# A change to a kernel

A Trainium2 kernel in raw Bass. Each change is traced through the code before it is run; then its result is given, and at the end why.

## The inputs

From the reference program:

~~~python
D_MODEL = 1024
BATCH = 1
SEQ = 256
DEPTH = 2
N_EVEN = (DEPTH + 1) // 2
N_ODD = DEPTH // 2
EPS = 1e-6
GDN_HEADS = D_MODEL // 256
GDN_DK = 128
GDN_DV = 128
GDN_CONV = 4
GDN_CHUNK = 64
SB_HEADS = D_MODEL // 128
SB_DH = 64
SB_BLOCK = 128
RET_HEADS = D_MODEL // 256
RET_DK = 256
RET_DV = 512
RET_CHUNK = 128
ROPE_BASE = 10000.0
FFN_HIDDEN = ((8 * D_MODEL // 3 + 255) // 256) * 256
GDN_QK = GDN_HEADS * GDN_DK
GDN_VW = GDN_HEADS * GDN_DV
SB_W = SB_HEADS * SB_DH
HYB_SPLITS = (GDN_QK, GDN_QK, GDN_VW, GDN_VW, GDN_HEADS, GDN_HEADS, SB_W, SB_W, SB_W)
HYB_IN = sum(HYB_SPLITS)
CONV_CH = 2 * GDN_QK + GDN_VW
MIX_W = GDN_VW + SB_W
RET_QK = RET_HEADS * RET_DK
RET_VW = RET_HEADS * RET_DV
RET_SPLITS = (RET_QK, RET_QK, RET_VW, RET_VW)
RET_IN = sum(RET_SPLITS)
MIX_WIDTH = D_MODEL
LRU_WIDTH = MIX_WIDTH // 2
LRU_BLOCKS = 8
LRU_BLOCK_DIM = LRU_WIDTH // LRU_BLOCKS
CONV_WIDTH = 4
LRU_C = 8.0
N_HEADS = 8
HEAD_DIM = (MIX_WIDTH - LRU_WIDTH) // N_HEADS
def setup_inputs(seed=0):
    out = dict(first_inputs(seed))
    for name, value in second_inputs(seed + 1).items():
        if name != "x":
            out[name + "_2"] = value
    return out
def setup_inputs(seed=0):
    import zlib
    import numpy as np
    out = dict(_drawn_inputs(seed))
    spreads = {}
    factors = {'sb_q_norm': 4.908,
     'sb_k_norm': 5.047,
     'lru_ba_2': 24.877,
     'lru_bx_2': 8.0,
     'cmp_pos_k_2': 33.556,
     'cmpk_b1_2': 50.342,
     'cmpk_b2_2': 64.0,
     'cmp_pos_v_2': 4.536,
     'cmpv_b1_2': 6.725,
     'cmpv_b2_2': 4.46,
     'gn_lru_g_2': 5.456,
     'gn_nsa_g_2': 5.116}
    for name, (base, spread) in spreads.items():
        noise = np.random.default_rng([zlib.crc32(name.encode()), seed]).standard_normal(out[name].shape)
        drawn = base * np.exp(spread * noise) if base else spread * noise
        out[name] = __import__('jax').numpy.asarray(drawn.astype(out[name].dtype))
    for name, factor in factors.items():
        out[name] = (out[name] * factor).astype(out[name].dtype)
    return out
~~~

## The kernel

This version passes the check below. Parts that the changes do not touch are left out, as marked.

~~~python
from contextlib import ExitStack
import numpy as np
import concourse.bass as bass
from concourse import mybir
F32 = mybir.dt.float32
F32R = mybir.dt.float32r
U32 = mybir.dt.uint32
ALU = mybir.AluOpType
AF = mybir.ActivationFunctionType
AX = mybir.AxisListType
P = 128
T = 256
D = 1024
KD = D // P
FH = 2816
FM = FH // P
EPS = 1e-6
# ... lines 18 to 23 left out
NEXP = 128
# ... lines 25 to 50 left out
class Signal:
    def __init__(self, handle):
        self.handle, self.value, self.at, self.known = handle, 0, {}, False
    def up(self, name=None):
        self.value += 1
        if name is not None:
            self.mark(name)
        return self.handle, 1
# ... lines 59 to 65 left out
    def now(self):
# ... lines 67 to 72 left out
    def then_inc(self, *a):
        return self
# ... lines 75 to 79 left out
class Weave:
# ... lines 81 to 98 left out
    def finish(self):
        while self.live:
            self.run(1)
# ... lines 102 to 132 left out
def bc(v, shape):
    return v.to_broadcast(list(shape))
def quarter(i):
    return slice(i * 128, (i + 1) * 128)
def heads4(v):
    return v.rearrange("p (h t) -> p h t", h=4)
def program(nc, dr, out):
# ... lines 140 to 143 left out
    def place(name, words, dt=F32, offset=None):
        if offset is None:
            offset = at[0]
            at[0] += 4 * words + (-4 * words) % 32
        return nc.alloc_sbuf_tensor_at(name, [P, words], dt, offset=offset)[:, :]
    o_g = at[0]
    gmem = place("gmem", 32768)
# ... lines 151 to 157 left out
    xr = place("xr", 4096, F32R).rearrange("p (s k t) -> p s k t", s=2, k=KD)
    xrf = place("xrf", 4096, F32, o_xr)
    o_x = at[0]
    xmem, ohr1 = place("xmem", 2048), place("oh_r1", 1024, F32R, o_x + 4096)
    wr = place("wr", NSPLIT * 2048, F32R).rearrange("p (i s n) -> p i s n", i=NSPLIT, s=2)
    cst0, cols = place("cst0", 512), place("cols", N_COL)
    small_v = place("small", 144)
    o_keep = at[0]
    keepm, keepr = place("keep", 1024), place("keep_r", 1024, F32R, o_keep)
# ... lines 167 to 172 stand in the diff
    gs = nc.dram_tensor("gs", [NEXP, P, 256], F32, kind="Internal").ap()
    x = xmem.rearrange("p (a n) -> p a n", a=2)
    raws = [rawm[:, i * UNIT:(i + 1) * UNIT] for i in range(NRAW)]
    ident, ones, iota, tri = (cst0[:, quarter(i)] for i in range(4))
    cact, epsc = small_v[:, 132:140], small_v[:, 140:141]
    gmat = gmem.rearrange("p (t e) -> p t e", t=T)
    def bank(i, k=1):
        return PS[:, i, :] if k == 1 else PS[:, i:i + k, :]
# ... lines 181 to 185 left out
    def row(name, a=0, n=None):
# ... lines 187 to 235 left out
    NU = len(units)
    base_v = [NU - 3 * NEXP - 43, NU - NEXP]
# ... lines 238 to 257 left out
    X = Trio("main", sem)
    N = Trio("norm", sem)
# ... lines 260 to 262 left out
    A = Trio("ada", sem)
    R = Trio("ret", sem)
    S = Trio("nsa", sem)
    L = Trio("lru", sem)
    Q = Trio("route", sem)
    Z = Trio("spread", sem)
# ... lines 269 to 275 left out
    cmp_in, lru_in, att_in, ln1_in, sub_in, ln2_in, xs_out = (
# ... lines 277 to 332 left out
    rtmp = [rest[:, 0:256], rest[:, 256:512]]
    rob = [v[:, 512 * i:512 * i + 512] for v in (keepm, ohm, crf, rcon) for i in range(2)]
# ... lines 335 to 340 stand in the diff
    M.get(3200)
    btok, b2v = M.get(280), M.get(128)
# ... lines 343 to 369 left out
    ering, tring = [M.get(512) for _ in range(4)], [M.get(512) for _ in range(4)]
    nscr = M.get(512)
# ... lines 372 to 377 stand in the diff
    sc2 = [M.get(2048, (16, 128)) for _ in range(2)]
    keep = keepm.rearrange("p (j t) -> p j t", j=4)
    gate2 = keepr[:, 512:1024].rearrange("p (s t) -> p s t", s=2)
# ... lines 381 to 398 left out
    l2g, l2b = xrf[:, 2048:3072], ohm
# ... lines 400 to 422 left out
    def order(s):
        bg = Weave()
# ... lines 425 to 529 left out
        for st in range(3):
# ... lines 531 to 533 left out
        for st in range(12):
# ... lines 535 to 566 left out
    def retention(s, bg):
# ... lines 568 to 580 left out
        for u in range(16):
# ... lines 582 to 591 left out
            bg.run(1)
        bg.until_done(products)
        s["ret_scale"](6)
        s["ret_scale"](7)
        for k in range(16):
# ... lines 597 to 608 stand in the diff
    def mod_dst(m):
        return mod_rows[m // 2][0][:, 512 * (m % 2):512 * (m % 2) + 512]
# ... lines 611 to 618 left out
    def tensor_program(pe):
        n_unit = [0]
        drained = {}
        def claim(*banks):
            for b in banks:
                if b in drained:
                    pe.wait_ge(*drained.pop(b))
        def mm(o, pairs, first=True, final=True, skip=False):
            for i, (a, b) in enumerate(pairs):
                ins = pe.matmul(o, a, b, start=first and i == 0, stop=final and i == len(pairs) - 1,
                                skip_group_check=skip)
            return ins
# ... lines 631 to 635 left out
        def busy(b, n):
            claim(b)
            for _ in range(n):
                pe.matmul(bank(b), ident, cst0, start=True, stop=True)
# ... lines 640 to 723 left out
        def turn4(b, src, t0, sig):
            for j in range(4):
                ins = pe.transpose(bank(b)[:, quarter(j)], src[:, t0 + 128 * j:t0 + 128 * j + 128], ident)
            ins.then_inc(*sig)
# ... lines 728 to 744 left out
        def add_up(m):
# ... lines 746 to 749 left out
            drained[b] = X.dve["mod", m]
        def stick_q():
            pass
        def first_norm(g):
# ... lines 754 to 757 left out
            for a in range(2):
                pe.wait_ge(*N.dve["hyb", "h", a, g])
                b = 4 + 2 * a + g
                claim(b)
                turn4(b, hy_h[:, a, :], 512 * g, N.pe.up(("hyb", "t", a, g)))
# ... lines 763 to 780 stand in the diff
            if i == 0:
                claim(b)
            col_unit(bank(b)[:, 256 * i:256 * i + 256], xr)
# ... lines 784 to 936 left out
        def stick():
            sq, sk, sv_ = sqkv
# ... lines 939 to 1264 left out
        def mix_out(l, k):
# ... lines 1266 to 1269 left out
            elif k == 6:
                out_last(2, rows_of(xr), (6, 7), ("l1", l))
            for i in range(4):
# ... lines 1273 to 1292 stand in the diff
            drained[b] = X.act["pq", l, p]
        def scan(l):
# ... lines 1295 to 1388 left out
    def scalar_program(act):
        ahead = Ahead()
        def f(o, a, func, **k):
            return act.activation(o, a, func, **k)
        def split(step=1):
            for j in ahead.to_split(step):
                if j in whole:
                    continue
                k = place_of[j]
                act.wait_ge(raw_in[j % NRAW], 16 * (j // NRAW + 1))
                if k >= NSPLIT:
                    act.wait_ge(*W.pe[halved[k - NSPLIT]])
                hi = halves_of(j)[0]
                *first, (a, b, c) = parts_of(j)
                for a_, b_, c_ in first:
                    f(hi[:, a_:b_], raws[j % NRAW][:, a_:b_], AF.Identity, scale=c_)
                if c is None:
                    f(hi[:, a:b], raws[j % NRAW][:, a:b], AF.Copy).then_inc(*W.act.up(j))
                else:
                    f(hi[:, a:b], raws[j % NRAW][:, a:b], AF.Identity, scale=c).then_inc(*W.act.up(j))
        def done():
            return W.pe[ahead.unit]
        def root(T_, name, v):
# ... lines 1412 to 1418 left out
        def softplus(T_, name, v, tmp):
# ... lines 1420 to 1422 left out
            f(a, a, AF.Exp, scale=-1.0).then_inc(*T_.act.up((name, "exp")))
            act.wait_ge(*T_.dve[name, "w"])
            f(q, w, AF.Ln).then_inc(*T_.act.up((name, "ln")))
        def hi_of(tag, dst, a, g, b):
            act.wait_ge(*N.pe[tag, "t", a, g])
            f(dst[:, 0, 4 * g:4 * g + 4, quarter(a)], bank(b).rearrange("p (k t) -> p k t", k=4),
              AF.Copy).then_inc(*N.act.up((tag, "hi", a, g)))
# ... lines 1430 to 1434 left out
        def first_sums():
            act.wait_ge(x_in, 16)
# ... lines 1437 to 1460 stand in the diff
            if i:
                c, m = p // 2, 2 * (p % 2)
                act.wait_ge(*done())
                f(hy_cb[c][:, m:m + 2, 3:259], bank(2 + p % 2).rearrange("p (m t) -> p m t", m=2),
                  AF.Copy).then_inc(*X.act.up(("qkv", p)))
# ... lines 1466 to 1565 left out
        def stick():
            sq, sk, _ = sqkv
# ... lines 1568 to 1594 left out
            for a in range(2):
                act.wait_ge(*K.pe["o", a])
                f(oab[:, a, 512:1024], bank(2 + a), AF.Copy).then_inc(*K.act.up(("o", a)))
            yield
        def hybrid_turn(g):
            for a in range(2):
                hi_of("hyo", xr, a, g, 2 + a if g else 4 + a)
        def hybrid_out(k):
            if k in (2, 3):
                ahead.step()
            else:
# ... lines 1606 to 1611 stand in the diff
                    act.wait_ge(*A.pe[n])
                    f(ada_dst(n), bank(3 if part == 0 else 7), AF.Copy).then_inc(*A.act.up(("row", n)))
# ... lines 1614 to 1620 left out
        def ffn_in(l, m, i):
# ... lines 1622 to 1624 left out
            if i:
# ... lines 1626 to 1630 left out
                f(sg[:, m % 2], bank(FFN_BANKS[m % 3], 2)[:, :, 256:512], AF.Copy).then_inc(*X.act.up(("low", l, m)))
# ... lines 1632 to 1635 left out
        def ffn_hi(l, m):
            act.wait_ge(*X.dve["gu", l, m])
            f(hid[:, 0, m, :], sg[:, m % 2, 0, :], AF.Copy).then_inc(*X.act.up(("hid", l, m)))
        def ffn_out_(l, k):
            if k < FM - 2:
                split()
            else:
                ahead.step()
            if k < 2:
# ... lines 1645 to 1650 stand in the diff
            for hh in range(4):
                yield
                yield
        def ret_v(n, i):
            split()
            if i == 3:
                act.wait_ge(*done())
                for a in range(2):
                    f(rv[:, a, n * 512:(n + 1) * 512], bank(2 * ((n + 1) % 2) + a), AF.Copy).then_inc(*X.act.up(("rv", n, a)))
        def ret_products():
            ss = small_v[:, 0:8]
            for hh in range(4):
                for a in range(2):
# ... lines 1664 to 1666 left out
                    f(rob[2 * hh + a], bank(b), AF.Square,
                      accum_out=ss[:, 4 * a + hh:4 * a + hh + 1]).then_inc(*R.act.up(("sq", hh, a)))
# ... lines 1669 to 1682 left out
        def ret_turn(j):
            hi_of("ro", oT, j % 2, j // 2, 5 if j == 7 else 4)
        def ret_out_(k):
            if k < 14:
                split()
            else:
# ... lines 1689 to 1694 stand in the diff
                    for g in range(2):
                        hi_of("x2", xr, a, g, 4 + 2 * a + g)
                split(0)
        def mix_col(l, i):
# ... lines 1699 to 1704 left out
            for j in range(i - 3 if i == 15 else i - 1, i + 1):
                c = MIX_COLS[j]
                src = bank(j // 2 % 2)[:, 256 * (j % 2):256 * (j % 2) + 256]
                bias = col(f"bin{l}", c)
# ... lines 1709 to 1712 left out
                elif c < 12:
                    f(nqT[:, c - 8, :], src, AF.Identity, bias=qb8[:, 4 * l + c - 8:4 * l + c - 7],
                      scale=0.125).then_inc(*X.act.up(("col", l, j)))
                elif c in (12, 15):
                    f(kv[:, c // 15, :], src, AF.Identity, bias=bias).then_inc(*X.act.up(("col", l, j)))
                else:
                    for g in range(2):
                        r = slice(64 * g, 64 * g + 64)
                        f(kz[r, g, c - 13, :], src[r], AF.Identity,
                          bias=bias[r]).then_inc(*X.act.up(("col", l, j) if g else None))
# ... lines 1723 to 1726 left out
        def cmp_hidden(l):
            act.wait_ge(*S.pe["h", l])
            for i in range(2):
# ... lines 1730 to 1733 left out
                else:
                    act.wait_ge(*zeroed[l, "hv"])
                    f(hv4[:, :, :, 0:15], bc(h.unsqueeze(2), [64, 2, 4, 15]), AF.Gelu_apprx_tanh,
                      bias=col(f"b1v{l}")[r]).then_inc(*S.act.up(("h", l, 1)))
# ... lines 1738 to 1745 left out
        def lru_decay(l):
            for j, (dst, bias) in enumerate(((ra, "ba"), (ri, "bx"))):
                act.wait_ge(*L.pe["r", l, j])
                for m in range(4):
                    f(dst[:, m, :], PS[:, 4 + 2 * j + m // 2, 256 * (m % 2):256 * (m % 2) + 256], AF.Sigmoid,
                      bias=col(f"{bias}{l}", m)).then_inc(*L.act.up(("r", l, j) if m == 3 else None))
# ... lines 1752 to 1781 left out
        def att_exp(l, st):
# ... lines 1783 to 1788 left out
            for i in range(nh):
                hh = h0 + i
                f(dst[:, i, :], src[:, i, :], AF.Exp, bias=nmx[:, br, a, hh:hh + 1],
                  accum_out=smx[:, br, a, hh:hh + 1]).then_inc(*S.act.up(("e", l, st) if i == nh - 1 else None))
# ... lines 1793 to 1804 left out
        def nsa_turn(l, a):
            act.wait_ge(*S.dve["sum", l, a])
            if a == 0:
                act.wait_ge(*S.act["ss", l, 1])
            f(nscr, onsa[:, a, :], AF.Square, accum_out=rn[:, 2 + a:3 + a]).then_inc(*S.act.up(("ss", l, a)))
            hi_of(("on", l), xr, a, 1, 3 * a)
            if a == 0:
                root(S, ("on", l), rn[:, 2:4])
        def mix_half(l):
            split()
# ... lines 1815 to 1820 stand in the diff
            for a in range(2):
                v = small_v[:, 25 + 2 * a:26 + 2 * a]
# ... lines 1823 to 1831 stand in the diff
        def peer_q(l, p, i):
# ... lines 1833 to 1839 stand in the diff
                act.wait_ge(*X.pe["ps", l, p])
                for a in range(2):
                    f(sc2[a][:, 2 * p:2 * p + 2, :], bank(4 + p % 4)[:, 256 * a:256 * a + 256].rearrange(
                        "p (i k) -> p i k", i=2), AF.Copy).then_inc(*X.act.up(("ps", l, p) if a else None))
# ... lines 1844 to 1856 left out
        def spread(l, a):
            act.wait_ge(*Q.dve["keep", l, a])
            for i in range(34):
                if i < 32:
# ... lines 1861 to 1869 left out
                    f(oha[:, g, :, :], ohaf[:, g, :, :], AF.Relu, scale=-1.0,
                      bias=1.0).then_inc(*Z.act.up(("oh", l, a, i)))
# ... lines 1872 to 1879 left out
        late = []
# ... lines 1881 to 1900 left out
        def halve(l, e):
            act.wait_ge(*X.dve["w", l, e])
            if e >= 3:
                act.wait_ge(*W.pe[base_v[l] + e - 3])
            f(c_at[e % 3][:, 0, :], gel[e % 8], AF.Copy).then_inc(*X.act.up(("c", l, e)))
        def peer_v(l, e):
            if e + 2 < NEXP:
                halve(l, e + 2)
                split()
            else:
# ... lines 1911 to 1916 stand in the diff
               "gate_rows": gate_rows, "gab_rows": gab_rows, "stick_rows": stick_rows, "gdn": gdn, "stick_q": stick_q, "stick": stick, "add_up": add_up,
# ... lines 1918 to 1929 left out
    def vector_program(dve):
        ahead = Ahead()
        def ts(o, a, s1, s2, op0, op1=None):
            if op1 is None:
                return dve.tensor_scalar(o, a, s1, None, op0)
            return dve.tensor_scalar(o, a, s1, s2, op0, op1)
        def tt(o, a, b, op):
            return dve.tensor_tensor(o, a, b, op)
        def stt(o, a, s, b, op0, op1):
            return dve.scalar_tensor_tensor(out=o, in0=a, scalar=s, in1=b, op0=op0, op1=op1)
        def own(T_):
            dve.wait_ge(*T_.dve.now)
        def split(step=1):
            for j in ahead.to_split(step):
                hi, lo = halves_of(j)
                if j in whole:
                    dve.wait_ge(raw_in[j % NRAW], 16 * (j // NRAW + 1))
                    dve.wait_ge(*W.pe[halved[place_of[j] - NSPLIT]])
                    dve.tensor_copy(hi, raws[j % NRAW][:, 0:units[j][1]]).then_inc(*W.dve.up())
                    own(W)
                else:
                    dve.wait_ge(*W.act[j])
                *first, (a, b, c) = parts_of(j)
                for a_, b_, c_ in first:
                    stt(lo[:, a_:b_], raws[j % NRAW][:, a_:b_], c_, hi[:, a_:b_].bitcast(F32), ALU.mult, ALU.subtract)
                if c is None:
                    tt(lo[:, a:b], raws[j % NRAW][:, a:b], hi[:, a:b].bitcast(F32), ALU.subtract).then_inc(*W.dve.up(j))
                else:
                    stt(lo[:, a:b], raws[j % NRAW][:, a:b], c, hi[:, a:b].bitcast(F32), ALU.mult,
                        ALU.subtract).then_inc(*W.dve.up(j))
# ... lines 1960 to 1966 left out
        def root(T_, name, v, scale, eps):
# ... lines 1968 to 1987 left out
        def softplus(T_, name, v, tmp):
# ... lines 1989 to 2003 left out
            dve.reciprocal(w, w).then_inc(*T_.dve.up())
# ... lines 2005 to 2009 left out
            stt(v, v, 0.0, q, ALU.max, ALU.add).then_inc(*T_.dve.up((name, "sp")))
        def lo_of(tag, dst, a, g, b):
            d = dst[:, :, 4 * g:4 * g + 4, quarter(a)]
# ... lines 2013 to 2020 stand in the diff
                zero(hy_cb[c][:, :, 0:3], [P, 4, 3]).then_inc(*C.dve.up())
            split(0)
            for l in range(2):
                ts(lam8[:, 4 * l:4 * l + 4], col(f"lam{l}", 0, 4), -1.0, None, ALU.mult).then_inc(*L.dve.up())
                ts(qb8[:, 4 * l:4 * l + 4], col(f"bin{l}", 8, 4), 0.125, None, ALU.mult).then_inc(*L.dve.up())
            softplus(L, "lam", lam8, lamt)
            own(L)
            ts(lam8, lam8, -8.0, None, ALU.mult).then_inc(*L.dve.up("lam"))
        def first_sums():
            v, t, y = (small_v[:, i:i + 2] for i in (2, 4, 0))
            dve.wait_ge(*N.act["hyb", "sq", 1])
            ts(v, v, 1.0 / D, EPS, ALU.mult, ALU.add).then_inc(*N.dve.up())
# ... lines 2033 to 2077 left out
        def add_up(m):
            d = mod_dst(m)
            dve.wait_ge(*X.pe["added", m])
            tt(d, d, bank(mod_bank(m)), ALU.add).then_inc(*X.dve.up(("mod", m)))
        def stick_q():
            tmp = sk_aT.rearrange("p h t -> p (h t)")[:, 0:1024]
            dve.wait_ge(hyb_in, 112)
            stt(sbq, sbq, 0.125, sbk, ALU.mult, ALU.mult).then_inc(*K.dve.up())
            dve.wait_ge(*K.act["sq", 0])
            dve.tensor_reduce(small_v[:, 44:60], tmp.rearrange("p (h e) -> p h e", e=64), AX.X,
                              ALU.add).then_inc(*K.dve.up(("ss", 0)))
# ... lines 2089 to 2122 stand in the diff
                zero(re_b, [P, 2, 512]).then_inc(*A.dve.up(("zero", 1)))
            split(0)
# ... lines 2125 to 2157 left out
        def gdn():
# ... lines 2159 to 2232 left out
            ss = small_v[:, 36:44]
# ... lines 2234 to 2272 left out
        def stick():
            sq, sk, _ = sqkv
            tmp = sk_aT.rearrange("p h t -> p (h t)")[:, 0:1024].rearrange("p (a n) -> p a n", a=2)
            ss = small_v[:, 44:76]
# ... lines 2277 to 2318 left out
        def hybrid_turn(g):
# ... lines 2320 to 2325 left out
            stt(top(2), top(2), 1.0, nf0, ALU.add, ALU.mult).then_inc(*X.dve.up())
        def residual(name, gt, tmp, tag=None):
            ahead.step()
            for a in range(2):
                for n in range(2):
                    dve.wait_ge(*(done() if (a, n) == (1, 1) else X.pe["half", name, a, n]))
                    e = slice(512 * n, 512 * n + 512)
                    i = 2 * a + n
                    b = {"hyb out": 0, "ffn out": 4, "ret out": 0}[name if isinstance(name, str) else name[0]] + i
                    tt(tmp[:, a, e], bank(b), gt[:, e], ALU.mult).then_inc(*X.dve.up())
# ... lines 2336 to 2346 stand in the diff
            elif k == 2:
# ... lines 2348 to 2353 stand in the diff
                if is_scale(n):
                    if n % 2 == 0:
                        dve.wait_ge(nm1_in, 16 if part == 0 else 32)
                    d = ada_dst(n)
                    dve.wait_ge(*A.pe[n])
                    stt(d, bank(3 if part == 0 else 7), 1.0, d, ALU.add, ALU.mult).then_inc(*A.dve.up(("row", n)))
            dve.wait_ge(*A.dve["zero", part])
# ... lines 2361 to 2395 left out
        def ffn_lo(l, m):
            dve.wait_ge(*X.act["hid", l, m])
            tt(hid[:, 1, m, :], sg[:, m % 2, 0, :], hid[:, 0, m, :].bitcast(F32),
               ALU.subtract).then_inc(*X.dve.up(("hid", l, m)))
        def ffn_out_(l, k):
            if k < FM - 2:
# ... lines 2402 to 2407 stand in the diff
                dve.wait_ge(*A.act["row", 13 if l else 1])
                residual(("ffn out", l), top(3 if l == 0 else 9), ff_h, None if l else "ret")
# ... lines 2410 to 2448 left out
        def ret_root():
            ss = small_v[:, 0:8]
            dve.wait_ge(*R.act["sq", 3, 1])
            ts(ss, ss, 1.0 / 512, EPS, ALU.mult, ALU.add).then_inc(*R.dve.up())
            newton(R, "rstd", small_v[:, 16:24], ss, small_v[:, 8:16])
        def ret_scale(j):
# ... lines 2455 to 2458 left out
            stt(v, rob[j], small_v[:, 16 + 4 * a + hh:17 + 4 * a + hh], v, ALU.mult, ALU.mult).then_inc(*R.dve.up(("og", j)))
        def ret_turn(j):
            lo_of("ro", oT, j % 2, j // 2, 5 if j == 7 else 4)
        def ret_out_(k):
            if k < 14:
                split()
# ... lines 2465 to 2471 stand in the diff
                    for g in range(2):
                        lo_of("x2", xr, a, g, 4 + 2 * a + g)
# ... lines 2474 to 2479 stand in the diff
                dve.wait_ge(att_in[l], 48)
                dve.wait_ge(*done())
                for a in range(2):
                    tt(vtok[:, a, :], bank(2 + a)[:, 0:280], btok, ALU.add).then_inc(*X.dve.up(("vtok", l, a)))
        def mix_conv(l, m):
# ... lines 2485 to 2487 left out
            for j in range(4):
                s, wc = lcb[:, m, j:j + 256], col(f"conv{l}", j * 4 + m)
                if j == 0:
                    ts(d, s, wc, col(f"convb{l}", m), ALU.mult, ALU.add).then_inc(*L.dve.up())
# ... lines 2492 to 2606 left out
        def mix_sum_a(l, n):
# ... lines 2608 to 2610 left out
            for a in range(2):
                v = my[:, a, 512 * n:512 * n + 512]
                stt(v, bank(a), rn[:, a:a + 1], v, ALU.mult, ALU.add).then_inc(*X.dve.up(("out a", l, n, a)))
        def nsa_turn(l, a):
            lo_of(("on", l), xr, a, 1, 3 * a)
            if a == 0:
                dve.wait_ge(*S.act["ss", l, 0])
                root(S, ("on", l), rn[:, 2:4], 1.0 / 512, LN_EPS)
        def mix_half(l):
# ... lines 2620 to 2625 stand in the diff
        def layer_norm(tag, src, g, b_, split_):
            st = small_v[:, 0:24].rearrange("p (a s) -> p a s", a=2)
            mv = small_v[:, 24:28]
            if tag[0] == "l2":
                dve.wait_ge(ln2_in[tag[1]], 48)
            else:
                dve.wait_ge(ln1_in[tag[1]], 32)
# ... lines 2633 to 2638 stand in the diff
                    v = src[:, a, 512 * i:512 * i + 512]
                    if tag[0] == "l1":
                        stt(v, bank(2 + 2 * a + i), rn[:, 2 + a:3 + a], v, ALU.mult,
                            ALU.add).then_inc(*X.dve.up(("mix out", tag[1], 2 * a + i)))
# ... lines 2643 to 2676 stand in the diff
            dve.wait_ge(sub_in[l], 32)
            ts(rsm, i16, 0.0, None, ALU.mult).then_inc(*Q.dve.up())
# ... lines 2679 to 2810 left out
        def halve(l, e):
            dve.wait_ge(*X.act["c", l, e])
            tt(c_at[e % 3][:, 1, :], gel[e % 8], c_at[e % 3][:, 0, :].bitcast(F32),
               ALU.subtract).then_inc(*X.dve.up(("c", l, e)))
# ... lines 2815 to 2819 left out
            weigh(l, 2)
# ... lines 2821 to 2826 stand in the diff
            elif e + 1 < NEXP:
# ... lines 2828 to 2830 left out
        order({"prologue": prologue, "first_sums": first_sums, "first_norm": first_norm, "modulate": modulate, "ada_norm": ada_norm, "qkv": qkv_, "conv": conv,
# ... lines 2832 to 2844 left out
    def sync_program(sp):
        n_load = [0]
        def load():
# ... lines 2848 to 2851 left out
            if j >= NRAW:
                k = j - NRAW
                sp.wait_ge(*(X.dve["used", k] if k in added else (W.pe if k in plain else W.dve)[k]))
# ... lines 2855 to 2865 left out
        for j in range(NRAW):
# ... lines 2867 to 2873 stand in the diff
                    for e in range(4, 8):
                        reload(l, e)
                if base_v[l] < j < base_v[l] + NEXP:
                    reload(l, j - base_v[l] + 7)
            load()
        for a in range(2):
            sp.wait_ge(*N.dve[("l2", 1), "x", a])
            sp.dma_start(out[128 * a:128 * a + 128, :], x[:, a, :]).then_inc(out_sem, 16)
        sp.wait_ge(out_sem, 32)
    def pool_program(pool):
# ... lines 2884 to 2900 left out
        def aux(part):
            load(top(5 if part == 0 else 8), row("nm1" if part == 0 else "nf1"), nm1_in)
            for n in MOD_PARTS[part]:
# ... lines 2904 to 2910 left out
                for q in range(4):
                    u = 4 * n + q
                    if u - 4 * MOD_PARTS[part][0] >= NAUX:
                        pool.wait_ge(*A.dve["aux", u - NAUX])
# ... lines 2915 to 2917 left out
        pool.wait_ge(*X.dve["hyb out", 3])
        aux(0)
        pool.wait_ge(*X.dve["ffn out", 0, 3])
# ... lines 2921 to 2923 left out
        for l in range(2):
# ... lines 2925 to 2931 stand in the diff
            o = CST["cmpb"][0]
# ... lines 2933 to 2938 left out
            for g in range(2):
                pool.wait_ge(*zeroed.now)
# ... lines 2941 to 2944 left out
            for i, (src, pos) in enumerate(((0, "posk"), (1, "posv"))):
                for g in range(2):
                    r = slice(64 * g, 64 * g + 64)
                    k4 = kv[r, src, :].rearrange("p (c l) -> p l c", l=16)
                    for half in range(2):
                        pb = bc(col(f"{pos}{l}", 16 * half, 16)[r].unsqueeze(2), [64, 16, 15])
                        if i + g + half:
                            pool.wait_ge(*kin_made.now)
                        pool.tensor_tensor(kin[r, i, 16 * half:16 * half + 16, 15 * g:15 * g + 15],
                                           k4[:, :, half:half + 15], pb,
                                           ALU.add).then_inc(*kin_made.up(l if i + g + half == 3 else None))
            load(alr[:, 0:3072], const("alibi0", 3072), att_in[l])
            load(ident_r, const("ident"), att_in[l])
# ... lines 2958 to 2964 stand in the diff
            pool.wait_ge(*W.pe[base_v[l] - 1])
            pool.wait_ge(xs_out[l], 16)
            load(xrf[:, 0:2048], xs, ln2_in[l])
            load(l2g, row(f"l2g{l}"), ln2_in[l])
            load(l2b, row(f"l2b{l}"), ln2_in[l])
# ... lines 2970 to 2973 left out
        s.value, s.known = 0, True
# ... lines 2975 to 3141 left out
~~~

## The check

Each version is built for the chip and then run in the instruction-level simulator with its race detector on. The run must end, and the outputs must be finite and agree with the reference within bounds. A version can fail by a data race, a semaphore race, a deadlock, NaN or inf, wrong values, a read of memory that it has not written, or a refusal by the build. The simulator fills memory that was never written with NaN and refuses most reads of bytes that still belong to an earlier tile. The race detector takes semaphore waits and drains, with what follows from them, as order. Queue order serves between TensorE's matmuls and transposes, except in the row-tile case below; on another engine it does not order a compute instruction's write after an earlier compute instruction's read, whatever the distance. It also counts as data races, when nothing orders them, two engines on one PSUM bank and 32-partition quadrant, reads included; two matmuls from different row tiles of one tiling mode into one bank and quadrant; and two Pool instructions in which different Q7 cores both read or both write the same 16 partitions, the cores being counted from each operand's start partition. A wait on an engine's compute instruction covers its earlier compute instructions. Most reads of SBUF or PSUM bytes last written under another tensor's name are refused, padding included.

## Change 1, to the kernel above

~~~diff
--- before.py
+++ after.py
@@ -167,6 +167,7 @@
     o_oh = at[0]
     ohm, ohr0 = place("oh", 1024), place("oh_r0", 1024, F32R, o_oh)
     rawm = place("raw", NRAW * UNIT)
+    sel = place("sel", 1, F32R)
     assert at[0] <= nc.sbuf_usable_end, (at[0], nc.sbuf_usable_end)
     PS = ctx.enter_context(nc.psum_tensor("psum", [P, 8, 512], F32))
     xs = nc.dram_tensor("xs", [P, 2048], F32, kind="Internal").ap()
@@ -335,6 +336,7 @@
     rAT = rest[:, 512:2048].rearrange("p (h t) -> p h t", h=4)
     re_tmp = rest.rearrange("p (a n) -> p a n", a=2)
     aux_of = [ff_aux, re_aux]
+    mod_diag = [gmem[:, 22016 + 128 * a:22144 + 128 * a] for a in range(2)]
     FFN_BANKS = (0, 4, 6)
     bias_of, acc_of = [ff_b, re_b], [ff_acc, re_acc]
     M = Room(gmem, [(0, 32768)])
@@ -372,6 +374,7 @@
     assert M.spans[0][0] <= 32768 - 2048
     my = gmem[:, 32768 - 2048:32768].rearrange("p (a n) -> p a n", a=2)
     l1g, l1b = crf, ohm
+    ln_diag = [ering[0][:, quarter(a)] for a in range(2)]
     M = Room(gmem, [(16384, 32768)])
     skT, i16 = M.get(256, (2, 128)), M.get(16)
     pqT = gmem[:, 0:4096].rearrange("p (i t) -> p i t", i=16)
@@ -597,12 +600,19 @@
             s["ret_out"](k)
             if k < 2:
                 s["ret_turn"](6 + k)
-        bg.finish()
+            if k == 8:
+                bg.finish()
     def routing(s, l):
         yield from s["scan"](l)
         yield from s["router"](l, 0)
         yield from in_turn(s["spread"](l, 0), s["router"](l, 1))
         yield from s["spread"](l, 1)
+    turn_banks = {("ffn", 0): (4, 6), "ret": (2, 4), ("ffn", 1): (4, 6), ("l1", 0): (6, 0), ("l1", 1): (6, 0), ("l2", 0): (4, 6)}
+    def bias_of_norm(tag):
+        late = xr.rearrange("p s k t -> p (s k t)")[:, 3072:4096]
+        return late if tag[0] == "l2" else keepr
+    def turn_bank(tag, a, g):
+        return turn_banks[tag][a] + g
     norms = {"hyb": (hy_h, hy_sh, hy_aa), ("ffn", 0): (ff_h, top(1), top(2)), "ret": (re_h, top(4), top(5)),
              ("ffn", 1): (ff_h, top(7), top(8))}
     mod_rows = [(hy_sh, 0), (hy_aa, 1)] + [(top(i), 2 + i) for i in range(4)]
@@ -763,18 +773,26 @@
                 drained[b] = N.dve["hyb", "lo", a, g]
             if g:
                 fresh.append("hyb")
-        def ada_norm(tag):
-            h = norms[tag][0]
-            busy(3 if tag == "ret" else 7, 4)
-            for a in range(2):
+        def norm_turn(tag, src, diag):
+            bias = bias_of_norm(tag)
+            pe.wait_ge(*N.dve[tag, "bias"])
+            for a in range(2):
+                for k in range(KD):
+                    b = turn_bank(tag, a, k // 4)
+                    if k % 4 == 0:
+                        claim(b)
+                    mm(bank(b)[:, quarter(k % 4)], [(bias[:, quarter(k)], bc(sel, [P, P]))], True, False, True)
+            for a in range(2):
+                pe.wait_ge(*N.dve[tag, "diag", a])
                 for g in range(2):
                     pe.wait_ge(*N.dve[tag, "h", a, g])
-                    b = 4 + 2 * a + g
-                    claim(b)
-                    turn4(b, h[:, a, :], 512 * g, N.pe.up((tag, "t", a, g)))
+                    b = turn_bank(tag, a, g)
+                    for k in range(4 * g, 4 * g + 4):
+                        ins = mm(bank(b)[:, quarter(k % 4)], [(src[:, a, quarter(k)], diag[a])], False, True, True)
+                    ins.then_inc(*N.pe.up((tag, "t", a, g)))
                     drained[b] = N.dve[tag, "lo", a, g]
-                if a == 0:
-                    busy(3, 1)
+        def ada_norm(tag):
+            norm_turn(tag, norms[tag][0], mod_diag)
             fresh.append(tag)
         def qkv_(p, i):
             b = 2 + p % 2
@@ -1273,20 +1291,11 @@
                 drained[2 + i] = X.dve["mix out", l, i]
         def layer_norm(tag, src, g, b_, split):
             if split:
-                busy(7, 7)
-                for a in range(2):
-                    for g_n in range(2):
-                        pe.wait_ge(*N.dve[tag, "x half" if (a, g_n) == (1, 0) else "x", a])
-                        b = 4 + 2 * a + g_n
-                        claim(b)
-                        turn4(b, x[:, a, :], 512 * g_n, N.pe.up((tag, "t", a, g_n)))
-                        drained[b] = N.dve[tag, "lo", a, g_n]
-                    if a == 0:
-                        busy(1, 1)
+                norm_turn(tag, x, ln_diag)
         def peer_start(l):
             fresh.append(("l1", l))
         def peer_q(l, p, i):
-            b = p % 4
+            b = (p + 2) % 4
             if i == 0:
                 claim(b)
             col_unit(bank(b)[:, 256 * i:256 * i + 256], xr)
@@ -1437,24 +1446,30 @@
             for a in range(2):
                 f(hy_h[:, a, :], x[:, a, :], AF.Square,
                   accum_out=small_v[:, 2 + a:3 + a]).then_inc(*N.act.up(("hyb", "sq", a)))
+        def norm_hi(tag):
+            for a in range(2):
+                for g in range(2):
+                    hi_of(tag, xr, a, g, turn_bank(tag, a, g))
+        def norm_bias(tag, row_):
+            f(bias_of_norm(tag), row_, AF.Copy).then_inc(*N.act.up((tag, "bias")))
         def first_norm(g):
             for a in range(2):
                 hi_of("hyb", xr, a, g, 4 + 2 * a + g)
         def modulate(m, q):
             split()
         def ada_norm(tag):
-            ss = small_v[:, 0:2]
             name = {("ffn", 0): ("hyb out",), "ret": ("ffn out", 0), ("ffn", 1): ("ret out",)}[tag]
             used = {("ffn", 0): hy_tmp, "ret": ff_h, ("ffn", 1): re_tmp}[tag]
             for a in range(2):
-                act.wait_ge(*X.dve[(*name, 2 * a + 1)])
-                f(used[:, a, :], x[:, a, :], AF.Square, accum_out=ss[:, a:a + 1]).then_inc(*N.act.up((tag, "sq", a)))
-            for a in range(2):
+                for n in range(2):
+                    i, e = 2 * a + n, slice(512 * n, 512 * n + 512)
+                    act.wait_ge(*X.dve[(*name, i)])
+                    f(used[:, a, e], x[:, a, e], AF.Square,
+                      accum_out=small_v[:, i:i + 1]).then_inc(*N.act.up((tag, "sq", i)))
+                v = small_v[:, 4 + a:5 + a]
                 act.wait_ge(*N.dve[tag, "var", a])
-                f(ss[:, a:a + 1], ss[:, a:a + 1], AF.Sqrt).then_inc(*N.act.up((tag, "root", a)))
-            for a in range(2):
-                for g in range(2):
-                    hi_of(tag, xr, a, g, 4 + 2 * a + g)
+                f(v, v, AF.Sqrt, bias=epsc).then_inc(*N.act.up((tag, "root", a)))
+            norm_hi(tag)
             split(0)
         def qkv_(p, i):
             split()
@@ -1606,6 +1621,9 @@
                 split()
             if k == 0:
                 act.preload_act_table(AF.Sqrt)
+                act.wait_ge(*X.dve["mod", 6])
+                act.wait_ge(*X.dve["mod", 7])
+                norm_bias(("ffn", 0), norms["ffn", 0][1])
         def mods(part):
             def row_(n):
                 if not is_scale(n):
@@ -1645,6 +1663,9 @@
                 (ffn_gate, ffn_hi)[k](l, FM - 1)
             if k == FM - 4:
                 act.preload_act_table(AF.Sqrt)
+            if l == 0 and k == FM - 8:
+                act.wait_ge(*A.act["row", 3])
+                norm_bias("ret", norms["ret"][1])
         def ret_qk(p, i):
             split()
         def ret_scores():
@@ -1689,6 +1710,9 @@
                 ahead.step()
             if k == 8:
                 act.preload_act_table(AF.Sqrt)
+            if k == 9:
+                act.wait_ge(*A.act["row", 9])
+                norm_bias(("ffn", 1), norms["ffn", 1][1])
         def mix_start(l):
             if l == 0:
                 for a in range(2):
@@ -1815,6 +1839,8 @@
         def mix_out(l, k):
             if k == 4:
                 split()
+                act.wait_ge(ln1_in[l], 32)
+                norm_bias(("l1", l), l1b)
             elif k < 7:
                 ahead.step()
         def layer_norm(tag, src, g, b_, split_):
@@ -1823,9 +1849,7 @@
                 act.wait_ge(*N.dve[tag, "var", a])
                 f(v, v, AF.Sqrt).then_inc(*N.act.up((tag, "root", a)))
             if split_:
-                for a in range(2):
-                    for g_n in range(2):
-                        hi_of(tag, xr, a, g_n, 4 + 2 * a + g_n)
+                norm_hi(tag)
                 split(0)
         def peer_start(l):
             pass
@@ -1833,7 +1857,7 @@
             split()
             if i:
                 act.wait_ge(*done())
-                f(pqT[:, 2 * p:2 * p + 2, :], bank(p % 4).rearrange("p (m t) -> p m t", m=2),
+                f(pqT[:, 2 * p:2 * p + 2, :], bank((p + 2) % 4).rearrange("p (m t) -> p m t", m=2),
                   AF.Copy).then_inc(*X.act.up(("pq", l, p)))
         def scan(l):
             for p in range(8):
@@ -1911,6 +1935,9 @@
                 ahead.step()
             if e == NEXP - 8:
                 act.preload_act_table(AF.Sqrt)
+            if l == 0 and e == NEXP - 16:
+                act.wait_ge(ln2_in[l], 48)
+                norm_bias(("l2", l), l2b)
         def peer_end(l):
             pass
         order({"prologue": prologue, "first_sums": first_sums, "first_norm": first_norm, "modulate": modulate, "ada_norm": ada_norm, "qkv": qkv_, "conv": conv,
@@ -2013,8 +2040,19 @@
             dve.wait_ge(*N.act[tag, "hi", a, g])
             tt(d[:, 1], bank(b).rearrange("p (k t) -> p k t", k=4), d[:, 0].bitcast(F32),
                ALU.subtract).then_inc(*N.dve.up((tag, "lo", a, g)))
+        def norm_lo(tag):
+            if tag[0] == "l2":
+                own(N)
+            for a in range(2):
+                for g in range(2):
+                    lo_of(tag, xr, a, g, turn_bank(tag, a, g))
+        def norm_bias(tag, row_):
+            t = bias_of_norm(tag)[64:128]
+            dve.wait_ge(*N.act[tag, "bias"])
+            tt(t, row_[64:128], t.bitcast(F32), ALU.subtract).then_inc(*N.dve.up((tag, "bias")))
         def prologue():
             dve.wait_ge(start_in, 16)
+            tt(sel, ident[:, 0:1], ident[:, 64:65], ALU.add).then_inc(*N.dve.up())
             dve.wait_ge(col_in, 16)
             ts(epsc, ones[:, 0:1], EPS, None, ALU.mult).then_inc(*G.dve.up("epsc"))
             for c in range(3):
@@ -2089,34 +2127,19 @@
         def first_norm(g):
             for a in range(2):
                 lo_of("hyb", xr, a, g, 4 + 2 * a + g)
+        def row_var(tag, a):
+            ss = small_v[:, 2 * a:2 * a + 2]
+            dve.wait_ge(*N.act[tag, "sq", 2 * a + 1])
+            dve.tensor_scalar(small_v[:, 4 + a:5 + a], ss[:, 0:1], ss[:, 1:2], 1.0 / D, ALU.add, ALU.mult).then_inc(*N.dve.up((tag, "var", a)))
+        def row_scale(tag, v, diag, a):
+            dve.wait_ge(*N.act[tag, "root", a])
+            dve.reciprocal(v, v).then_inc(*N.dve.up())
+            own(N)
+            ts(diag[a], ident, v, None, ALU.mult).then_inc(*N.dve.up((tag, "diag", a)))
         def ada_norm(tag):
-            h, sh, aa = norms[tag]
-            ss = small_v[:, 0:2]
-            if tag == ("ffn", 0):
-                dve.wait_ge(*X.dve["hyb out", 3])
-            if tag == "ret":
-                dve.wait_ge(*A.act["row", 3])
-                dve.wait_ge(*X.dve["ffn out", 0, 3])
-            if tag == ("ffn", 1):
-                dve.wait_ge(*A.act["row", 9])
-                dve.wait_ge(*A.act["row", 13])
-            if tag == "ret":
-                dve.wait_ge(*A.dve.now)
-            for a in range(2):
-                v = ss[:, a:a + 1]
-                dve.wait_ge(*N.act[tag, "sq", a])
-                ts(v, v, 1.0 / D, EPS, ALU.mult, ALU.add).then_inc(*N.dve.up((tag, "var", a)))
-                if a:
-                    tt(h[:, a, :], x[:, a, :], aa, ALU.mult).then_inc(*N.dve.up())
-                dve.wait_ge(*N.act[tag, "root", a])
-                dve.reciprocal(v, v).then_inc(*N.dve.up())
-                own(N)
-                for g in range(2):
-                    e = slice(512 * g, 512 * g + 512)
-                    stt(h[:, a, e], h[:, a, e], v, sh[:, e], ALU.mult, ALU.add).then_inc(*N.dve.up((tag, "h", a, g)))
-            for a in range(2):
-                for g in range(2):
-                    lo_of(tag, xr, a, g, 4 + 2 * a + g)
+            row_var(tag, 1)
+            row_scale(tag, small_v[:, 5:6], mod_diag, 1)
+            norm_lo(tag)
             if tag == ("ffn", 0):
                 zero(ff_b, [P, 2, 512]).then_inc(*A.dve.up(("zero", 0)))
             if tag == "ret":
@@ -2336,11 +2359,18 @@
                     own(X)
                     key = (name, i) if isinstance(name, str) else (*name, i)
                     tt(x[:, a, e], x[:, a, e], tmp[:, a, e], ALU.add).then_inc(*X.dve.up(key))
-                if a == 0 and tag:
-                    if A.dve.value:
-                        dve.wait_ge(*A.dve.now)
-                    own(X)
-                    tt(norms[tag][0][:, 0, :], x[:, 0, :], norms[tag][2], ALU.mult).then_inc(*N.dve.up())
+                    if tag:
+                        if i == 0 and A.dve.value:
+                            dve.wait_ge(*A.dve.now)
+                        if tag == "ret" and i == 2:
+                            dve.wait_ge(*A.act["row", 7])
+                        own(X)
+                        tt(norms[tag][0][:, a, e], x[:, a, e], norms[tag][2][:, e],
+                           ALU.mult).then_inc(*N.dve.up((tag, "h", a, n)))
+                        if i == 1:
+                            row_var(tag, 0)
+                        if i == 2:
+                            row_scale(tag, small_v[:, 4:5], mod_diag, 0)
         def hybrid_out(k):
             if k == 3:
                 residual("hyb out", top(0), hy_tmp, ("ffn", 0))
@@ -2348,6 +2378,8 @@
                 ahead.step()
             else:
                 split()
+            if k == 0:
+                norm_bias(("ffn", 0), norms["ffn", 0][1])
         def mods(part):
             own_b, acc = bias_of[part], acc_of[part]
             def row_(n):
@@ -2402,6 +2434,8 @@
                 split()
                 if k < 2:
                     (ffn_product, ffn_lo)[k](l, FM - 1)
+                if l == 0 and k == FM - 8:
+                    norm_bias("ret", norms["ret"][1])
             elif k == FM - 2:
                 ahead.step()
             else:
@@ -2465,7 +2499,10 @@
             elif k == 14:
                 ahead.step()
             else:
+                dve.wait_ge(*A.act["row", 13])
                 residual("ret out", top(6), re_tmp, ("ffn", 1))
+            if k == 9:
+                norm_bias(("ffn", 1), norms["ffn", 1][1])
         def mix_start(l):
             if l == 0:
                 for a in range(2):
@@ -2474,6 +2511,8 @@
                 split(0)
         def mix_col(l, i):
             split()
+            if l and i in (2, 3):
+                late_rows(("l2", 0), l2b, i - 2)
         def mix_rows(l, i):
             split()
             if i == 2:
@@ -2620,6 +2659,7 @@
             split()
         def mix_out(l, k):
             if k == 4:
+                norm_bias(("l1", l), l1b)
                 split()
             elif k == 5:
                 ahead.step()
@@ -2633,6 +2673,22 @@
             ahead.step()
             if tag[0] == "l1":
                 dve.wait_ge(*S.dve[("on", tag[1]), "rstd"])
+            def center(a, h):
+                e = slice(512 * h, 512 * h + 512)
+                stt(x[:, a, e], src[:, a, e], mv[:, 2 * a:2 * a + 1], g[:, e], ALU.subtract,
+                    ALU.mult).then_inc(*N.dve.up((tag, "h", a, h)))
+            def scale(a):
+                v = mv[:, 2 * a + 1:2 * a + 2]
+                if split_:
+                    row_scale(tag, v, ln_diag, a)
+                else:
+                    dve.wait_ge(*N.act[tag, "root", a])
+                    dve.reciprocal(v, v).then_inc(*N.dve.up())
+            def finish(a, h):
+                e = slice(512 * h, 512 * h + 512)
+                own(N)
+                stt(x[:, a, e], x[:, a, e], mv[:, 2 * a + 1:2 * a + 2], b_[:, e], ALU.mult,
+                    ALU.add).then_inc(*N.dve.up((tag, "x", a) if h else None))
             for a in range(2):
                 for i in range(2):
                     dve.wait_ge(*(done() if (a, i) == (1, 1) else X.pe["half", tag, a, i]))
@@ -2643,34 +2699,36 @@
                     else:
                         stt(v, xo[:, a, 512 * i:512 * i + 512], ALPHA, bank(2 * a + i), ALU.mult,
                             ALU.add).then_inc(*X.dve.up(("y", tag[1], 2 * a + i)))
-                own(X)
-                for i in range(2):
-                    dve.bn_stats(st[:, a, 6 * i:6 * i + 6], src[:, a, 512 * i:512 * i + 512]).then_inc(*N.dve.up())
+                    own(X)
+                    dve.bn_stats(st[:, a, 6 * i:6 * i + 6], v).then_inc(*N.dve.up())
                 own(N)
                 dve.bn_aggr(mv[:, 2 * a:2 * a + 2], st[:, a, :]).then_inc(*N.dve.up())
                 own(N)
                 ts(mv[:, 2 * a + 1:2 * a + 2], mv[:, 2 * a + 1:2 * a + 2], 1.0, LN_EPS, ALU.mult,
                    ALU.add).then_inc(*N.dve.up((tag, "var", a)))
-            for a in range(2):
-                dve.wait_ge(*N.act[tag, "root", a])
-                dve.reciprocal(mv[:, 2 * a + 1:2 * a + 2], mv[:, 2 * a + 1:2 * a + 2]).then_inc(*N.dve.up())
-                own(N)
-                for h in range(1 + a):
-                    e = slice(512 * h, 512 * h + 512) if a else slice(0, D)
-                    stt(x[:, a, e], src[:, a, e], mv[:, 2 * a:2 * a + 1], g[:, e], ALU.subtract,
-                        ALU.mult).then_inc(*N.dve.up())
-                    own(N)
-                    stt(x[:, a, e], x[:, a, e], mv[:, 2 * a + 1:2 * a + 2], b_[:, e], ALU.mult,
-                        ALU.add).then_inc(*N.dve.up((tag, "x half" if h < a else "x", a)))
+                if a and not split_:
+                    finish(0, 0)
+                    finish(0, 1)
+                center(a, 0)
+                scale(a)
+                if a and not split_:
+                    finish(1, 0)
+                center(a, 1)
             if split_:
-                for a in range(2):
-                    for g_n in range(2):
-                        lo_of(tag, xr, a, g_n, 4 + 2 * a + g_n)
-            split(0)
+                norm_lo(tag)
+                split(0)
+            else:
+                finish(1, 1)
+        def late_rows(tag, b_, a):
+            dve.wait_ge(*N.pe[tag, "t", a, 1])
+            stt(x[:, a, :], x[:, a, :], small_v[:, 25 + 2 * a:26 + 2 * a], b_, ALU.mult,
+                ALU.add).then_inc(*N.dve.up((tag, "x", a)))
         def peer_start(l):
             pass
         def peer_q(l, p, i):
             split()
+            if p == 1:
+                late_rows(("l1", l), l1b, i)
         def pair_of(a, p):
             return [(sc2[a][:, i, :], sv[:, i, :], siu[:, i, :]) for i in (2 * p, 2 * p + 1)]
         def scan(l):
@@ -2821,6 +2879,8 @@
         def peer_v(l, e):
             if e + 3 < NEXP:
                 weigh(l, e + 3)
+            if l == 0 and e == NEXP - 16:
+                norm_bias(("l2", l), l2b)
             if e + 2 < NEXP:
                 halve(l, e + 2)
                 split()
@@ -2867,7 +2927,7 @@
             load()
         for j in range(NU):
             for l in range(2):
-                if j == base_v[l] - NEXP - 16:
+                if j == base_v[l] - NEXP - 9:
                     sp.wait_ge(*N.dve[("l1", l), "x", 1])
                     sp.dma_start(xs, xmem).then_inc(xs_out[l], 16)
                 if j == base_v[l] - 1:
@@ -2925,7 +2985,7 @@
             if l == 0:
                 pool.wait_ge(*X.dve["ffn out", 1, 3])
             else:
-                pool.wait_ge(*N.dve[("l2", 0), "x", 1])
+                pool.wait_ge(*X.dve["y", 0, 3])
             load(w1, dr["cmp_w1"][l].rearrange("p l i n -> p l (i n)"), cmp_in[l])
             load(w2, dr["cmp_w2"][l], cmp_in[l])
             load(b2v, row(f"b2v{l}"), cmp_in[l])
@@ -2958,7 +3018,7 @@
             load(btok, row(f"btok{l}"), att_in[l])
             load(l1g, row(f"l1g{l}"), ln1_in[l])
             load(l1b, row(f"l1b{l}"), ln1_in[l])
-            pool.wait_ge(*N.dve[("l1", l), "x", 1])
+            pool.wait_ge(*N.dve[("l1", l), "h", 1, 1])
             load(skT, dr["subk"][l].rearrange("c p k -> p c k"), sub_in[l])
             load(i16, const("iota16"), sub_in[l])
             pool.wait_ge(*Z.dve["g", l, 1, 31])
~~~

### Trace

1. The hunks, in diff order.
- `sel`: one F32R word per partition, 32 bytes of SBUF.
- `mod_diag` in `gmem` 22016..22271; `ln_diag` in `ering[0]`.
- `bg.finish()` moves to k == 8 of `retention`. `turn_banks`, `bias_of_norm` and `turn_bank` are new.
- PE: `norm_turn` replaces the `turn4` transposes. It issues bias matmuls from `keepr` or the tail of `xr`, then data matmuls against a diagonal. `peer_q` banks move to `(p + 2) % 4`.
- ACT: `norm_hi`, `norm_bias`, four Squares per norm with sums in `small_v` 0..3, roots at 4..5, and bias preparation in `hybrid_out`, `ffn_out_`, `ret_out_`, `mix_out`, `peer_v`.
- DVE: `norm_lo`, `norm_bias`, `sel`, `row_var`, `row_scale`; `residual` now makes h by halves; `layer_norm` is split into `center`, `scale`, `finish`; `late_rows` completes x later.
- SP: the `xs` store moves from offset 16 to 9 before the u units. Pool: two waits change.

2. Operands of the bias matmul. `tt(sel, ident[:, 0:1], ident[:, 64:65], ALU.add)` gives 1 at partitions 0 and 64 and 0 elsewhere. ACT copies the bias row to F32R on all partitions, and DVE turns partitions 64..127 into `row - hi`. The contraction is therefore hi[0] + lo[64], the full bias, for every token column. lhsT is `bias[:, quarter(k)]`, [128, 128] F32R; rhs is `sel` broadcast to [128, 128], F32R. Both are in SBUF, the output is 128 fp32 columns of PSUM, and both are written under their own names. PE waits on `N.dve[tag, "bias"]`, which follows the `sel` increment on the same semaphore. This closes.

3. The scaled transpose. `(src[:, a, quarter(k)], diag[a])` computes src.T @ diag(rstd), which is the transposed normalised row without its bias. `ts(diag[a], ident, v, None, ALU.mult)` writes the diagonal before `("diag", a)`, and the h halves are awaited. The algebra is right if each data matmul adds onto the bias in PSUM.

4. Does it add? The helper issues `pe.matmul(o, a, b, start=first and i == 0, stop=...)`. The bias call is
`mm(bank(b)[:, quarter(k % 4)], [(bias[:, quarter(k)], bc(sel, [P, P]))], True, False, True)`.
So `first` is True for every k, not only for `k % 4 == 0`. Trips by hand for `("ffn", 0)`, a = 0, where `turn_bank` gives bank 4 for k 0..3 and bank 5 for k 4..7:
- k = 0: clear the bits of bank 4, write columns 0..127, set their bits.
- k = 1: start again. The Trainium skill's PSUM page says that a starting matmul clears the bits over the whole 2 KiB bank on the quadrants it writes, whichever bytes it writes. The output spans 128 partitions, so all four quadrants are cleared. Columns 0..127 keep their data but lose their bits; columns 128..255 gain theirs.
- k = 2: only 256..383 remain set.
- k = 3: only 384..511 remain set.
- k = 4..7 do the same in bank 5, ending with only 384..511 set there.
For a = 1, banks 6 and 7 end likewise.

5. The data matmuls then run with `first` False. At k = 0, columns 0..127 have clear bits, so by the same page the result overwrites and the bias is lost. The same holds at k = 1 and k = 2. At k = 3 the bits are set and the sum is right. At k = 4, 5, 6 the bias is lost, and at k = 7 it is kept. No later data matmul restores anything. Feature blocks 0, 1, 2, 4, 5, 6 of `xr` thus lack their bias: 768 of 1024 features, for both token halves.

6. Could something stop this first, or excuse it? `skip=True` passes `skip_group_check`, so the group check is told to stay out. PE writes land in issue order, so reordering does not help. No memset or other start lies between. The arrangement in which the bits survive would be a start on the first matmul of each bank only; the printed argument is the constant True.

7. Does the lost bias matter? For `("ffn", 0)` the row is `norms["ffn", 0][1]` = `top(1)`, the modulation shift for m = 6, 7. For "ret" and `("ffn", 1)` it is `top(4)` and `top(7)`, again modulation rows. The old code added the same row through `stt(h, h, v, sh, ...)`. Dropping it over three quarters of the features alters the inputs of both FFNs and the retention. For `("l1", l)` and `("l2", 0)` the LayerNorm bias is dropped from `xr` as well, while `late_rows` adds it in full to x. Everything stays finite.

8. Waits and hangs. ACT in `ada_norm` does squares 0 and 1, then waits `var 0`; DVE issues `row_var(tag, 0)` at i == 1 after the residual keys 0 and 1. ACT's root 0 then meets `row_scale` at i == 2, before DVE's key 3 is needed, and root 0 needs nothing after key 1. ACT then waits key 2, which DVE raises before `row_scale`. No cycle. The moved `xs` store waits on `late_rows` at `peer_q` p = 1; the load window and lookahead code are left out, so its margin is not formed here.

9. Overlap in `("l2", 0)`. ACT's `hi_of` at a = 0, g = 1 writes `xr` words 1024..2047, part of the loaded xs that DVE reads through `xo`, whose definition is left out. Is ACT early? ACT takes both roots before `norm_hi`, and `("var", 1)` follows `own(X)` after the last `stt` on `xo`. Closed. `lo_of` at g = 0 overwrites `l2g` in words 2048..3071; `own(N)` in `norm_lo` follows the `center` reads. Closed. The bias words 3072..4095 are overwritten by `lo_of` at g = 1 only after PE's `("t", a, 1)`, behind all bias matmuls.

10. Banks. For `("l1", l)` the turns use 6, 7, 0, 1 while `layer_norm` drains 2..5 on DVE, so the live reads are elsewhere. `peer_q` begins at bank 2, and `drained[2 + i]` holds the mix output keys for its `claim`. For "ret", banks 4 and 5 are claimed after the residual's halves; the setter lines are left out. `late_rows` waits `N.pe[tag, "t", a, 1]` before rewriting x, which covers PE's reads of that half. No race is shown.

11. Weighing. The one fault that the printed lines establish is the repeated start in one bank, present on every schedule from the first `norm_turn`, with no error raised by it. Unseen lines leave small room for a race in the scratch ranges. The forecast is wrong finite values: the shift is missing in three of every four 128-feature blocks.

Verdict before the run: it gives wrong values (chance of passing: 6 in 100).

### Result

The version failed with a data race.

~~~text
RaceCondition: Single-core race (core 0)
WRITE(oh_65) without proper synchronization with prior op READ(oh_65) which is DVE instruction #2258, but this WRITE is only synchronized with DVE instructions through #2251. The current op is SDMA packets on SWDGE queue 0 (qPoolDynamic) engines 0,1,2,3,4,5,6,7,8,9,10,11,12,13,14,15 (#114 on engine 0).
Prior Instruction I-13648 : DVE TensorScalarPtr wait:S[norm_pe]>=42 out=[dt.float32@xmem_57_set+1024:[[2048, 128], [1, 1024]]] in=[dt.float32@xmem_57_set+1024:[[2048, 128], [1, 1024]], dt.float32@small_62_set+27:[[144, 128], [1, 1]], dt.float32@oh_65_set:[[1024, 128], [1, 1024]]] op0=AluOpType.mult reverse0=False op1=AluOpType.add reverse1=False apply_transpose=False is_tensor_scalar_addr=False is_scalar_tensor_tensor=True is_tensor_tensor_scan=False negate_second_output=False  update:S[norm_dve]++1
Current Instruction I-16354 :  PL DMACopy out=[dt.float32@oh_65_set:[[1024, 128], [1, 1024]]] in=[dt.float32@in_rows_set+22176:[[0, 128], [1, 1024]]] queue=qPoolDynamic mode=Copy oob_is_err=True cce_op=AluOpType.bypass single_packet=False ant_dge_precooked=False  update:S[ln1_in1]+=16
~~~

## Trying a fix

Pool DMA I-16354 loads a 1024-word row into `oh_65`; DVE I-13648, instruction #2258, still reads it, and the DMA is ordered only after DVE #2251. The reader writes `xmem_57_set+1024` with the scalar at `small_62_set+27`: `late_rows(("l2", 0), l2b, 1)`, issued at `mix_col` i = 3 of l = 1. The update `ln1_in1` and the lines `l1g, l1b = crf, ohm` identify the writer as `load(l1b, ...)`. Replacing Pool's wait on `("l2", 0), "x", 1` by `X.dve["y", 0, 3]` set it off. Pool needs the old wait immediately before this load; placing it there keeps the other loads early. Separately, steps 4 and 5 hold: repeated starts clear bias bits in a bank, so only k % 4 == 0 may start.

~~~diff
--- before.py
+++ after.py
@@ -782,5 +782,5 @@
                     if k % 4 == 0:
                         claim(b)
-                    mm(bank(b)[:, quarter(k % 4)], [(bias[:, quarter(k)], bc(sel, [P, P]))], True, False, True)
+                    mm(bank(b)[:, quarter(k % 4)], [(bias[:, quarter(k)], bc(sel, [P, P]))], k % 4 == 0, False, True)
             for a in range(2):
                 pe.wait_ge(*N.dve[tag, "diag", a])
@@ -3018,4 +3018,6 @@
             load(btok, row(f"btok{l}"), att_in[l])
             load(l1g, row(f"l1g{l}"), ln1_in[l])
+            if l:
+                pool.wait_ge(*N.dve[("l2", 0), "x", 1])
             load(l1b, row(f"l1b{l}"), ln1_in[l])
             pool.wait_ge(*N.dve[("l1", l), "h", 1, 1])
~~~

The restored wait covers DVE #2258 before the load overwrites `ohm`, and `late_rows` needs only PE's finished turn, so no cycle is apparent. Each bank now gets one start; the next three bias matmuls find clear bits and overwrite, and every data matmul then adds. The remaining risks are left-out scratch ranges, such as `skT` against `ln_diag`, and a later race in layer 1 that this one hid. Passing is more likely than not. Chance of passing: 72 in 100.

The patched version passed the check.

The run confirms that both edits together pass the check; it was not run on a chip. No run tested either hunk alone, so neither is proven by itself. The wait cures the race and keeps the change. "Pool needs the old wait immediately before this load" is too strict: before `load(l1g, ...)` would also serve.

## Why change 1 failed

The deciding rule is the check's: a write must be ordered after an earlier read on another engine. The Trainium skill's architecture page calls unsynchronised access to one memory by independent engines a real hazard. A chip could therefore add layer 1's bias row instead; not run. Before the change, Pool's wait on `N.dve[("l2", 0), "x", 1]` at the top of layer 1 ordered the load of `l1b` after every read of `l2b` in `layer_norm`.

The trace in hindsight. Step 10 went wrong. It says "`late_rows` waits `N.pe[tag, "t", a, 1]` before rewriting x" and ends "No race is shown". It checked who reads x, and never asked who next writes the operand `b_`. Step 1 noted only "two waits change" for Pool, and no later step took those waits up. The two aliases of `ohm`, the weakened wait, the later `load(l1b, ...)` and the `late_rows` call in `mix_col` are all printed.

Step 11's "The one fault that the printed lines establish" is therefore false. So is its remark that only unseen lines leave room for a race, and the verdict of wrong values names the wrong failure.

Steps 4 to 7 describe a second fault. By the skill's PSUM rule, repeated starts lose the bias of 6 × 128 = 768 features. The failing run ended before that comparison, and the patched version starts once in each bank of a turn, so no run shows this fault by itself.

To carry over. When a change moves a reading instruction later, or weakens a wait that ordered other engines' work after it, list every operand that the instruction reads, aliases included. Then find the next write to each buffer, by a DMA or by any engine, and the wait that holds it back.
